# A change to a kernel

A Trainium2 kernel in raw Bass. Each change is traced through the code before it is run; then its result is given, and at the end why.

## The inputs

From the reference program:

~~~python
D_MODEL = 2048
BATCH = 1
SEQ = 256
DEPTH = 1
CHUNK = 64
Q_BLOCK = 128
ROPE_THETA = 10000.0
EPS = 1e-6
DA_HEADS = 8
DA_HEAD_DIM = 128
DA_V_DIM = 2 * DA_HEAD_DIM
DA_QK_WIDTH = DA_HEADS * 2 * DA_HEAD_DIM
DA_WIDTH = DA_HEADS * DA_V_DIM
RW_HEAD_DIM = 64
RW_HEADS = D_MODEL // RW_HEAD_DIM
RW_WIDTH = RW_HEADS * RW_HEAD_DIM
RW_DECAY_RANK = max(32, int(round(math.sqrt(D_MODEL) * 1.8 / 32)) * 32)
RW_AAA_RANK = max(32, int(round(math.sqrt(D_MODEL) * 1.8 / 32)) * 32)
RW_GATE_RANK = max(32, int(round(0.6 * D_MODEL ** 0.8 / 32)) * 32)
RW_GN_EPS = 1e-5 * RW_HEAD_DIM
RW_TOTAL = 3 * RW_WIDTH + RW_DECAY_RANK + RW_AAA_RANK + RW_GATE_RANK
D_FF = -(-8 * D_MODEL // (3 * 256)) * 256
OFF_DA_Q = 0
OFF_DA_K = OFF_DA_Q + DA_QK_WIDTH
OFF_DA_V = OFF_DA_K + DA_QK_WIDTH
OFF_RW = OFF_DA_V + DA_WIDTH
OFF_GATE = OFF_RW + RW_TOTAL
N_IN = OFF_GATE + 2 * D_MODEL
HEAD_DIM = 64
S5_CH = D_MODEL // 4
S5_GROUP = 16
S5_NG = S5_CH // S5_GROUP
S5_P = 64
NSA_KV = 4
def setup_inputs(seed=0):
    out = dict(first_inputs(seed))
    for name, value in second_inputs(seed + 1).items():
        if name != "x":
            out[name + "_2"] = value
    return out
def setup_inputs(seed=0):
    import zlib
    import numpy as np
    out = dict(_drawn_inputs(seed))
    spreads = {}
    factors = {'b_gate': 8.0,
     'rw_w_up': 4.356,
     'rw_k_k': 8.106,
     'rw_ln_b': 8.0,
     's5_lambda_re_2': 64.0,
     's5_lambda_im_2': 64.0,
     's5_log_dt_2': 64.0,
     's5_b_re_2': 64.0,
     's5_b_im_2': 64.0,
     's5_c_re_2': 64.0,
     's5_c_im_2': 64.0,
     's5_b_glu_2': 64.0,
     'nsa_cmp_pos_2': 35.389,
     'rel_bias_2': 6.234,
     'ffn_conv_b_2': 34.545,
     'ln_g_2': 8.275,
     'ln_b_2': 8.452}
    for name, (base, spread) in spreads.items():
        noise = np.random.default_rng([zlib.crc32(name.encode()), seed]).standard_normal(out[name].shape)
        drawn = base * np.exp(spread * noise) if base else spread * noise
        out[name] = __import__('jax').numpy.asarray(drawn.astype(out[name].dtype))
    for name, factor in factors.items():
        out[name] = (out[name] * factor).astype(out[name].dtype)
    return out
~~~

## The kernel

This version passes the check below. Parts that the changes do not touch are left out, as marked.

~~~python
import math
from contextlib import ExitStack
import numpy as np
import concourse.bass as bass
from concourse import mybir
F32 = mybir.dt.float32
ALU = mybir.AluOpType
ACT = mybir.ActivationFunctionType
AX = mybir.AxisListType
P = 128
D = 2048
T = 256
DB = D // P
D_FF = 5632
FB = D_FF // P
DA_HEADS = 8
# ... lines 17 to 21 left out
C = 64
# ... lines 23 to 30 left out
ARENA = 19328
RING = 4
SLOT = 16 * 256
# ... lines 34 to 47 left out
        self.name, self.units, self.slots, self.blocks, self.layout = name, units, slots, blocks, layout
        self.slot, self.bank, self.store = slot, bank, store
# ... lines 50 to 55 left out
    for name, units, slots, blocks, layout in STAGES:
# ... lines 57 to 59 left out
    out, at, loads, bank, store = {}, {}, [], 0, 0
    for name, u in ORDER:
        _, units, slots, blocks, layout = shape[name]
# ... lines 63 to 67 left out
        at[name, u] = (here, bank, store)
# ... lines 69 to 74 left out
PLAN, UNIT_AT, LOADS, N_SLOTS, N_STORED = plan()
RW_PACK = ["mu_r", "mu_k", "mu_v", "w0", "a0", "k_k", "k_a", "r_k", "ln_w", "ln_b"]
RW_PW = 4 * P + len(RW_PACK)
HALF_AT = {"AR": 0, "rows": 256, "GK": 640, "GBR": 896}
# ... lines 79 to 137 left out
NSA_CONST_W = _at
# ... lines 139 to 145 left out
def nsa_constants(c):
# ... lines 147 to 150 left out
    end = 16 * np.arange(15).reshape(1, 15, 1) + 31
# ... lines 152 to 157 left out
def build(nc, t_in, t_out):
    ctx = ExitStack()
    with ctx:
        def sb(name, shape):
            return ctx.enter_context(nc.sbuf_tensor(name, shape, F32))
# ... lines 163 to 165 left out
        def sem(name):
            if name not in sems:
                sems[name] = ctx.enter_context(nc.semaphore(name))
            return sems[name]
        ring = sb("weight_ring", [P, RING, SLOT])
        xT = sb("xT", [P, DB, T])
        hT = sb("hT", [P, DB, T])
        yT = sb("yT", [P, DB, T])
        ostage = sb("out_stage", [P, RING, 512])
        arena = sb("arena", [P, ARENA])
# ... lines 176 to 178 left out
        psg = [ctx.enter_context(nc.psum_tensor(f"product_bank{i}", [P, 512], F32)) for i in range(4)]
# ... lines 180 to 189 left out
        def carve(*widths, at=0):
            out = []
            for w in widths:
                out.append(arena[:, at:at + w])
                at += w
            assert at <= ARENA, at
            return out
        units = scratch("units", [N_STORED, P, 512])
# ... lines 198 to 203 left out
        w_ready = [sem(f"weight_slot{s}_ready") for s in range(RING)]
        w_used = sem("weight_slots_used")
        bank_free = [sem(f"product_bank{s}_free") for s in range(4)]
        stored = [sem(f"out_stage{s}_stored") for s in range(RING)]
        def stream_weights(sp):
            for n, home in enumerate(LOADS):
                if n >= RING:
                    sp.wait_ge(w_used, n - RING + 1)
                sp.dma_start(ring[:, n % RING, :], weights[home, :, :]).then_inc(w_ready[n % RING], 16)
        def run(steps):
            for _ in steps:
                pass
# ... lines 216 to 224 left out
        def chain(*parts):
            for part in parts:
                yield from part
        def groups(eng, st, peel=False):
            def over(body):
                first = 1 if (st.bank < 4 or st.slot < RING or peel) else 0
                if st.units % 4 or st.units // 4 - first < 2 or st.slots < 1:
                    for u in range(st.units):
                        body(0, u)
                    return
                for u in range(4 * first):
                    body(0, u)
                with eng.Fori(first, st.units // 4) as i:
                    for j in range(4):
                        body(i, j)
            return over
# ... lines 241 to 247 stand in the diff
            per_slot = max(1, int(1 / st.slots))
            slots = int(max(1, st.slots))
            def unit(i, j):
# ... lines 251 to 257 stand in the diff
                        pe.wait_ge(w_ready[s], 16 * slots * i + 16 * (q // RING + 1))
                    cols = 256 * per_slot
                    w = ring[:, s, 0:st.blocks * cols].rearrange("p (k n) -> p k n", n=cols)
                    w = w[:, :, (j % per_slot) * 256:(j % per_slot) * 256 + 256]
                    for half in range(2):
                        for k in range(st.blocks):
                            kk = n * st.blocks + k
                            if chunks > 1 and isinstance(i, int) and i == j == half == 0 and k % (DB // chunks) == 0:
                                pe.wait_ge(sem(ready), count - chunks + 1 + k // (DB // chunks))
                            if st.layout == "T":
                                lhs, rhs = w[:, k, half * P:half * P + P], src[:, kk, :]
                            else:
                                lhs, rhs = src[:, kk, half * P:half * P + P], w[:, k, :]
                            out = bank[:, half * T:half * T + T]
                            first = kk == 0 and (slots == 1 or half == 0)
                            mm = pe.matmul(out, lhs, rhs, start=first, stop=kk == slots * st.blocks - 1,
                                           skip_group_check=slots > 1)
                    if j % per_slot == per_slot - 1:
                        mm.then_inc(w_used, 1)
# ... lines 277 to 282 stand in the diff
            b, s = seq % 4, pos % RING
            wait(pe, bank_free[b], seq // 4)
            pe.wait_ge(w_ready[s], 16 * (pos // RING + 1))
            w = ring[:, s, :].rearrange("p (k n) -> p k n", n=256)
            for half in range(2):
                for k in range(16):
                    if st.layout == "T":
                        lhs, rhs = w[:, k, half * P:half * P + P], src[:, k, :]
                    else:
                        lhs, rhs = src[:, k, half * P:half * P + P], w[:, k, :]
                    mm = pe.matmul(psg[b][:, half * T:half * T + T], lhs, rhs, start=k == 0, stop=k == 15)
                    if k == 7 or (k == 15 and half == 0):
                        yield
            mm.then_inc(w_used, 1)
            yield
        def quarters(pe, name, src, ready=None, count=1):
            if ready:
                pe.wait_ge(sem(ready), count)
            for u in range(PLAN[name].units):
                yield from unit_quarters(pe, name, u, src)
        def unit_done(eng, st, i, j):
            slots, per_slot = int(max(1, st.slots)), max(1, int(1 / st.slots))
            eng.wait_ge(w_used, i * 4 * slots + st.slot + (j // per_slot + 1) * slots)
        def store_units(act, name):
            st = PLAN[name]
            def unit(i, j):
                b, o = (st.bank + j) % 4, (st.store + j) % RING
                unit_done(act, st, i, j)
                wait(act, stored[o], 16 * i + 16 * ((st.store + j) // RING))
                act.activation(ostage[:, o, :], psg[b][:, :], ACT.Copy).then_inc(bank_free[b], 1)
                act.wait_ge(bank_free[b], i + (st.bank + j) // 4 + 1)
                row = i * 4 + (st.store + j)
                act.dma_start(units[bass.ds(row, 1), :, :].rearrange("o p n -> p (o n)") if not isinstance(row, int)
                              else units[row, :, :], ostage[:, o, :]).then_inc(stored[o], 16)
            groups(act, st)(unit)
        def store_unit(act, name, u):
            pos, seq, row = UNIT_AT[name, u]
            b, o = seq % 4, row % RING
            act.wait_ge(w_used, pos + 1)
            wait(act, stored[o], 16 * (row // RING))
            act.activation(ostage[:, o, :], psg[b][:, :], ACT.Copy).then_inc(bank_free[b], 1)
            act.wait_ge(bank_free[b], seq // 4 + 1)
            act.dma_start(units[row, :, :], ostage[:, o, :]).then_inc(stored[o], 16)
# ... lines 326 to 336 left out
        def unit_stored(eng, name, u):
            row = UNIT_AT[name, u][2]
            eng.wait_ge(stored[row % RING], 16 * (row // RING + 1))
        def stage_stored(eng, name):
            for u in range(max(0, PLAN[name].units - RING), PLAN[name].units):
                unit_stored(eng, name, u)
        def load_inputs(pool):
            pool.dma_start(xT[:, :, :], t_in["xT"]).then_inc(sem("x_loaded"), 16)
# ... lines 345 to 347 left out
            pool.memset(small[:, 1:2], DA_EPS)
            pool.memset(small[:, 2:3], GN_EPS)
            pool.memset(small[:, 3:4], LN_EPS)
            pool.memset(small[:, 4:5], math.pi / 2).then_inc(sem("small_set"), 1)
# ... lines 352 to 375 stand in the diff
                mm = pe.matmul(bank[:, 0:T], const("ones_mean"), sq[:, b, :], start=b == 0, stop=b == DB - 1)
            mm.then_inc(sem("norm_sum"), 1)
        def unit_sums(pe, name, src, done):
            st = PLAN[name]
            per_slot = max(1, int(1 / st.slots))
            def add(u):
                b = (st.bank + u) % 4
                pe.wait_ge(bank_free[b], (st.bank + u) // 4 + 1)
                for n in (2 * u, 2 * u + 1):
                    mm = pe.matmul(pm[0][:, 0:T], const("ones_mean"), src[:, n, :], start=n == 0, stop=n == DB - 1)
                return mm
            def after(u):
                released = u // per_slot * per_slot
                for v in range(max(0, released - per_slot), released) if u % per_slot == 0 else ():
                    add(v)
                if u == st.units - 1:
                    for v in range(released, st.units):
# ... lines 393 to 404 stand in the diff
                for h in range(2):
                    n = 2 * u + h
                    act.activation(yT[:, n, :], psg[b][:, h * T:h * T + T], ACT.Identity,
                                   scale=norm_param(gain)[:, n:n + 1])
# ... lines 409 to 415 stand in the diff
            return r
        def pre_norm_dve(dve, tag, gain, done):
            r = reciprocal_dve(dve, tag)
            for ck in chunks_of:
                for b in range(ck.start, ck.stop):
                    last = dve.scalar_tensor_tensor(hT[:, b, :], xT[:, b, :], norm_param(gain)[:, b:b + 1], r,
                                                    ALU.mult, ALU.mult)
                last.then_inc(sem(done), 1)
        def post_norm_dve(dve, tag, done):
            r = reciprocal_dve(dve, tag)
            dve.tensor_tensor(yT[:, chunks_of[0], :], yT[:, chunks_of[0], :], bc_b(r), ALU.mult)
            for c, ck in enumerate(chunks_of):
                if c + 1 < NCK:
                    nx = chunks_of[c + 1]
                    dve.tensor_tensor(yT[:, nx, :], yT[:, nx, :], bc_b(r), ALU.mult)
                dve.drain()
                dve.tensor_tensor(xT[:, ck, :], xT[:, ck, :], yT[:, ck, :], ALU.add).then_inc(sem(done), 1)
        def ln_product_pe(pe, name, src, n, **kw):
            products(pe, name, src, after=unit_sums(pe, name, yT, "ln_mean"), **kw)
            squares_pe(pe, f"ln{n}", pm[1])
        def ln_act(act, n):
            squares_act(act, f"ln{n}", yT, "ln_centred", NCK * n)
            root_act(act, f"ln{n}", pm[1], 3)
            for c, ck in enumerate(chunks_of):
                act.wait_ge(sem("ln_scaled"), NCK * (n - 1) + c + 1)
                for b in range(ck.start, ck.stop):
                    last = act.activation(xT[:, b, :], yT[:, b, :], ACT.Identity, bias=norm_param(f"ln_b{n - 1}")[:, b:b + 1],
                                          scale=norm_param(f"ln_g{n - 1}")[:, b:b + 1])
# ... lines 444 to 450 stand in the diff
                unit_done(dve, st, 0, u)
                dve.scalar_tensor_tensor(yT[:, two, :], xT[:, two, :], ALPHA,
                                         psg[b][:, :].rearrange("p (h t) -> p h t", h=2), ALU.mult, ALU.add)\
                    .then_inc(bank_free[b], 1)
# ... lines 455 to 457 left out
            for ck in chunks_of:
                dve.tensor_tensor(yT[:, ck, :], yT[:, ck, :], bc_b(r), ALU.subtract).then_inc(sem("ln_centred"), 1)
            reciprocal_dve(dve, f"ln{n}")
            for ck in chunks_of:
                dve.tensor_tensor(yT[:, ck, :], yT[:, ck, :], bc_b(r), ALU.mult).then_inc(sem("ln_scaled"), 1)
        rw = {}
        (rw["wl"], rw["al"], rw["gl"], rw["pack"], rw["p"], rw["x"], rw["sg"], rw["a"], rw["kk"],
         rw["sq"], rw["nrm"], rw["cum"], rw["cumex"], rw["Pex"], rw["Pin"], rw["Pinv"], rw["kka"], rw["Bt"],
# ... lines 466 to 479 left out
        def rw1_pool(pool):
            pool.memset(rwx[:, :, :, 0:1], 0.0).then_inc(sem("rw_prev_zero"), 1)
            stage_stored(pool, "lora")
            pool.dma_start(arena[:, 4096:4096 + 512], row_of("lora", 0)).then_inc(sem("lora_loaded"), 16)
            pool.dma_start(rw["gl"], row_of("lora", 1)).then_inc(sem("lora_loaded"), 16)
            for b in range(RW_TILES):
# ... lines 486 to 488 left out
                got = sem(f"rw1_in{s}")
                pool.dma_start(rwp[:, s, :], t_in["rw_pack"][b, :, :]).then_inc(got, 16)
                for c in range(3):
                    u = 8 * c + b // 2
                    unit_stored(pool, "rkv", u)
                    pool.dma_start(rwx[:, s, c, 1:257], row_of("rkv", u)[:, (b % 2) * T:(b % 2) * T + T])\
                        .then_inc(got, 16)
# ... lines 496 to 499 left out
        def rw1_dve(dve):
# ... lines 501 to 503 left out
            for n, (buf, mu) in enumerate([(rw["wl"], "mu_wl"), (rw["al"], "mu_al"),
# ... lines 505 to 510 left out
                last = dve.scalar_tensor_tensor(buf, rw["d"], misc(mu), buf, ALU.mult, ALU.add)
            last.then_inc(sem("lora_mixed"), 1)
# ... lines 513 to 586 left out
        def rw1_act(act):
# ... lines 588 to 590 left out
            def keep_tile(i, s):
# ... lines 592 to 598 left out
                for par in range(2):
                    src = rw_L[s][64 * par:64 * par + 64, :].rearrange("p (u t) -> p u t", u=4)
                    act.dma_start(lu[row, par, :, :, :], src).then_inc(stored_, 16)
# ... lines 602 to 612 left out
                act.activation(rw["sq"], rw["kk"], ACT.Square).then_inc(sem("rw1_kk_sq"), 1)
# ... lines 614 to 683 left out
        def inv_dve(dve):
            all_kept(dve)
            L = inv_L.rearrange("p (s t) -> p s t", s=C)
            M = inv_M.rearrange("p (c t) -> p c t", c=C)
# ... lines 688 to 701 left out
        GT = 4
# ... lines 703 to 903 left out
        def da_pe(pe):
# ... lines 905 to 909 left out
            def head(i, s):
# ... lines 911 to 934 left out
                mm.then_inc(sem("attn_out"), 1)
# ... lines 936 to 943 left out
        def da_dve(dve):
# ... lines 945 to 952 left out
            def head(i, s):
# ... lines 954 to 968 left out
                S = da_s.rearrange("p (m n) -> p m n", m=2)
# ... lines 970 to 986 left out
                for qb, (a, z) in enumerate([(0, 256), (256, 384)]):
                    last = dve.scalar_tensor_tensor(da_p[:, a:z], S[:, 1, a:z], da_st[:, 12 + qb:13 + qb], da_t[:, a:z],
                                                    ALU.mult, ALU.add)
                last.then_inc(sem("attn_probs"), 1)
# ... lines 991 to 996 left out
                for e in range(2):
                    o = oaT[:, 2 * h + e, :] if isinstance(h, int) else \
                        arena[:, bass.ds(h * 512 + e * 256, 256)]
                    last = dve.scalar_tensor_tensor(o, pm[3][:, e * T:e * T + T], da_st[:, 14 + e:15 + e], da_r,
                                                    ALU.mult, ALU.mult)
                last.then_inc(sem("attn_head_done"), 1)
# ... lines 1003 to 1005 left out
        def da_act(act):
            act.wait_ge(sem("lam_sum"), 1)
            act.activation(da_st[:, 2:4], pm[0][:, 0:2], ACT.Exp).then_inc(sem("lam_exp"), 1)
            def head(i, s):
# ... lines 1010 to 1012 left out
                S = da_s.rearrange("p (m n) -> p m n", m=2)
                for qb, (a, z) in enumerate([(0, 256), (256, 384)]):
                    for m in range(2):
                        n = 2 * qb + m
                        act.activation(S[:, m, a:z], S[:, m, a:z], ACT.Exp, scale=float(P) ** -0.5,
                                       bias=da_st[:, 4 + n:5 + n], accum_out=da_st[:, 8 + n:9 + n])
# ... lines 1019 to 1021 left out
                act.activation(da_pt, pm[2][:, 0:384], ACT.Copy).then_inc(sem("attn_pt"), 1)
# ... lines 1023 to 1033 left out
        mixT = hT[:, :, :]
# ... lines 1035 to 1040 left out
        def branch_a_act(act):
            st = PLAN["branch_a"]
            act.wait_ge(w_used, PLAN["gates"].slot + 16)
            for u in range(8):
# ... lines 1045 to 1049 left out
                act.activation(mixT[:, 2 * u:2 * u + 2, :], psg[b][:, :].rearrange("p (h t) -> p h t", h=2), ACT.Copy)\
                    .then_inc(bank_free[b], 1)
                yield
            act.drain().then_inc(sem("branch_a_ready"), 1)
        def gates_dve(dve):
# ... lines 1055 to 1062 left out
            dve.tensor_tensor(mixT, mixT, gates[:, 0:16, :], ALU.mult)
            dve.wait_ge(sem("gates_open"), 2)
            st = PLAN["branch_b"]
            for u in range(8):
                b = (st.bank + u) % 4
                unit_done(dve, st, 0, u)
                mix = mixT[:, 2 * u:2 * u + 2, :]
                g = gates[:, 16 + 2 * u:16 + 2 * u + 2, :]
                dve.tensor_tensor(g, psg[b][:, :].rearrange("p (h t) -> p h t", h=2), g, ALU.mult).then_inc(bank_free[b], 1)
                dve.drain()
                dve.tensor_tensor(mix, mix, g, ALU.add)
            dve.drain().then_inc(sem("mix_ready"), 1)
        def gates_act(act):
            for w in range(2):
                g = gates[:, 16 * w:16 * w + 16, :]
# ... lines 1078 to 1114 stand in the diff
        ST = 16
        (s5_u, s5_Er, s5_Ei, s5_x, s5_q, s5_w, _, s5_more) = carve(1024, 4096, 4096, 2048, 16 * 24, 2048, 4608, 1024)
        s5_t = yT.rearrange("p b t -> p (b t)")
        s5q = s5_q.rearrange("p (n b) -> p n b", b=16)
        s5_BC = [half[:, n:n + 512] for half in (s5_t[:, 2048:3072], s5_more) for n in (0, 512)]
        s5_wglu = s5_w.rearrange("p (k n) -> p k n", k=4)
        uT = s5_u.rearrange("p (b t) -> p b t", b=4)
        s5yT, s5zT = hT[:, 8:12, :], hT[:, 12:16, :]
# ... lines 1123 to 1125 left out
        def q5(name):
            return s5q[:, SQ.index(name), :]
        def s5_pool(pool):
            pool.wait_ge(sem("block1_done"), NCK)
# ... lines 1130 to 1139 left out
        def s5_angles_act(act):
            act.wait_ge(sem("block1_done"), NCK)
# ... lines 1142 to 1159 left out
        def s5_dve(dve):
# ... lines 1161 to 1241 left out
            for i in range(ST):
# ... lines 1243 to 1250 left out
                stt(xi5, pi, col("cr"), xi5, ALU.mult, ALU.add).then_inc(sem("s5_in_read"), 1)
# ... lines 1252 to 1268 left out
                S = s5_t[:, 3072 + 512 * (i % 2):3072 + 512 * (i % 2) + 512]
# ... lines 1270 to 1288 left out
        def s5_pe(pe):
# ... lines 1290 to 1298 left out
            def outputs(i):
# ... lines 1300 to 1303 left out
                S = s5_t[:, 3072 + 512 * (i % 2):3072 + 512 * (i % 2) + 512]
# ... lines 1305 to 1417 left out
        NH, NG, NCMP = 16, 4, 15
        (n_q, n_kd, n_v, n_kcs, n_bias, n_BC, n_g, n_oc) = carve(2048, 2048, 1024, 2 * 1028, 768, 480, 96, NSA_CONST_W)
        at = 2048 + 2048 + 1024 + 2056 + 768 + 480 + 96 + NSA_CONST_W
# ... lines 1421 to 1550 left out
        def nsa_act(act):
# ... lines 1552 to 1578 left out
            for h in range(NH):
# ... lines 1580 to 1590 left out
                act.activation(hT[r, 8 + b, :], bank[0][r, 0:256], ACT.Copy).then_inc(sem("attn_head_done"), 1)
        def nsa_dve(dve):
# ... lines 1593 to 1603 left out
            for h in range(NH):
# ... lines 1605 to 1638 left out
                for qb in range(2):
                    v = n_cs[:, 16 * qb:16 * qb + 15]
                    last = dve.tensor_scalar(v, v, n_st[:, 28 + qb:29 + qb], None, ALU.mult)
                last.then_inc(sem("attn_probs"), 1)
# ... lines 1643 to 1646 left out
        def xa_pool(pool):
            stage_stored(pool, "xq")
            pool.wait_ge(sem("ln_done"), NCK)
            for n in range(2):
                for dst, name in ((x_q, "xq"), (x_k, "mem_k"), (x_v, "mem_v")):
                    pool.dma_start(dst[:, 512 * n:512 * n + 512], row_of(name, n)).then_inc(sem("xa_in"), 16)
        def xa_pe(pe):
            pe.wait_ge(sem("xa_in"), 96)
            for h in range(XH):
                q, k = x_q[:, h * T:h * T + T], x_k[:, h * T:h * T + T]
                for qb in range(2):
                    mm = pe.matmul(pm[h][:, qb * T:qb * T + T], q[:, qb * P:qb * P + P], k, start=True, stop=True)
                mm.then_inc(sem("attn_scores"), 1)
            def turn(h):
                x_s, x_pt, x_st = x_bufs[h]
                pe.wait_ge(sem("attn_probs"), XA_AT + h + 1)
                for kb in range(2):
                    for qb in range(2):
                        mm = pe.transpose(psg[h][:, kb * T + qb * P:kb * T + qb * P + P],
                                          x_s[:, qb * T + kb * P:qb * T + kb * P + P], const("identity"))
                mm.then_inc(sem("attn_turned"), 1)
            def output(h):
# ... lines 1669 to 1671 left out
                for kb in range(2):
                    mm = pe.matmul(pm[h][:, 0:T], v[:, h // 2, kb, (h % 2) * P:(h % 2) * P + P],
                                   x_pt[:, kb * T:kb * T + T], start=kb == 0, stop=kb == 1)
                mm.then_inc(sem("attn_out"), 1)
# ... lines 1676 to 1680 left out
        def xa_act(act):
            sc = float(P) ** -0.5
            def exponentials(h):
                x_s, x_pt, x_st = x_bufs[h]
                act.wait_ge(sem("attn_max"), XA_SOFT_AT + h + 1)
                for qb in range(2):
                    act.activation(x_s[:, qb * T:qb * T + T], pm[h][:, qb * T:qb * T + T], ACT.Exp, scale=sc,
                                   bias=x_st[:, 2 + qb:3 + qb], accum_out=x_st[:, 4 + qb:5 + qb])
                act.drain().then_inc(sem("attn_exp"), 1)
            def turned(h):
                x_s, x_pt, x_st = x_bufs[h]
                act.wait_ge(sem("attn_turned"), XA_SOFT_AT + h + 1)
                act.activation(x_pt, psg[h][:, :], ACT.Copy).then_inc(sem("attn_pt"), 1)
# ... lines 1694 to 1696 left out
            for h in range(XH):
# ... lines 1698 to 1702 left out
                act.activation(xoT[:, h, :], pm[h][:, 0:T], ACT.Copy).then_inc(sem("attn_head_done"), 1)
        def xa_dve(dve):
# ... lines 1705 to 1711 left out
            for h in range(XH):
# ... lines 1713 to 1718 left out
                for qb in range(2):
                    v = x_s[:, qb * T:qb * T + T]
                    last = dve.tensor_scalar(v, v, x_st[:, 4 + qb:5 + qb], None, ALU.mult)
                last.then_inc(sem("attn_probs"), 1)
        CV_AT = FB * T
        (cv_p, cv_u, cv_t, cv_g) = carve(352, 4 * 516, 2 * 512, 2 * 256, at=CV_AT)
        cvu = cv_u.rearrange("p (s h t) -> p s h t", s=4, h=2)
        cvt = cv_t.rearrange("p (s h t) -> p s h t", s=2, h=2)
        cvg = cv_g.rearrange("p (s t) -> p s t", s=2)
# ... lines 1728 to 1783 stand in the diff
        RW1_LEAD, DA_LEAD, RW2_LEAD = 4, 14, 6
        def beside_rw1(n):
            return 2
        def beside_da(n):
            return 2 + (n % 5 in (1, 3))
        def beside_rw2(n):
            return 1
        INV_FIRST = 0.2
        def inverse_steps(n):
            done = lambda m: max(0, round((C - 1) * (INV_FIRST + (1 - INV_FIRST) * m / (5 * DA_HEADS)) ** (1 / 3)))
            return done(n + 1) - done(n)
# ... lines 1795 to 1806 left out
        def _(sp):
# ... lines 1808 to 1811 left out
        def _(pool):
# ... lines 1813 to 1823 left out
            pool.wait_ge(sem("ln_done"), 3 * NCK)
            pool.dma_start(t_out, xT[:, :, :]).then_inc(sem("out_written"), 16)
            pool.wait_ge(sem("out_written"), 16)
        @block.tensor
        def _(pe):
            pe.wait_ge(sem("consts_loaded"), 16)
            squares_pe(pe, "mix_pre", pm[0])
            products(pe, "lora", hT, ready="mix_in", count=NCK, chunks=NCK)
            for name, u in RKV_GROUPS[0]:
                run(unit_quarters(pe, name, u, hT))
            dense = chain(*(unit_quarters(pe, name, u, hT) for group in RKV_GROUPS[1:] + HEAD_GROUPS for name, u in group),
                          quarters(pe, "gates", hT),
                          quarters(pe, "branch_a", oaT, ready="attn_head_done", count=DA_HEADS))
            beside(dense, rw1_pe(pe), beside_rw1, RW1_LEAD)
            beside(dense, da_pe(pe), beside_da, DA_LEAD)
# ... lines 1839 to 1848 stand in the diff
            weave(chain(*(quarters(pe, name, xT) for name in SECOND)), beside_s5(s5_pe(pe), sb_pe(pe)), beside_mixers)
            nsa_pe(pe)
            ln_product_pe(pe, "out2", hT, 1)
# ... lines 1852 to 1859 stand in the diff
            squares_act(act, "mix_pre", xT, "x_loaded", 16)
            root_act(act, "mix_pre", pm[0], 0)
            store_units(act, "lora")
            for name, u in RKV_GROUPS[0]:
                store_unit(act, name, u)
            dense = chain(*(unit_store_quarters(act, name, u) for group in RKV_GROUPS[1:] + HEAD_GROUPS for name, u in group),
                          store_quarters(act, "gates"), branch_a_act(act))
            beside(dense, rw1_act(act), beside_rw1, RW1_LEAD)
            beside(dense, da_act(act), beside_da, DA_LEAD)
# ... lines 1869 to 1880 stand in the diff
            s5_angles_act(act)
            store_units(act, "u5")
            weave(chain(*(store_quarters(act, name) for name in SECOND)), beside_s5(s5_act(act), sb_act(act)), beside_mixers)
            nsa_act(act)
# ... lines 1885 to 1891 left out
        def _(dve):
# ... lines 1893 to 1895 left out
            run(rw1_dve(dve))
            inverse, first = inv_dve(dve), round((C - 1) * INV_FIRST ** (1 / 3))
            for _ in range(first):
                next(inverse)
# ... lines 1900 to 1905 stand in the diff
            post_norm_dve(dve, "ffn_post", "block1_done")
            run(beside_s5(s5_dve(dve), sb_dve(dve)))
            nsa_dve(dve)
            ln_dve(dve, 1, "out2")
# ... lines 1910 to 1912 left out
            ln_dve(dve, 3, "down2")
def slots_of(w, blocks, cols=256):
    rows, n = w.shape
    parts = rows // (P * blocks)
    s = w.reshape(parts, blocks, P, n // cols, cols).transpose(3, 0, 2, 1, 4)
    s = s.reshape(parts * (n // cols), P, blocks * cols)
# ... lines 1919 to 1925 left out
def second_parts(i, interleave):
    w = i["w_in_2"][0]
    cols = {"u5": (0, 512), "sqk": (512, 1536), "sv": (1536, 2048), "nq": (2048, 3072), "nkc": (3072, 3584)}
    parts = {n: slots_of(w[:, a:b], 16) for n, (a, b) in cols.items()}
# ... lines 1930 to 1972 left out
def lay_out(i):
# ... lines 1974 to 1978 left out
    parts = {
# ... lines 1980 to 2039 left out
~~~

## The check

Each version is built for the chip and then run in the instruction-level simulator with its race detector on. The run must end, and the outputs must be finite and agree with the reference within bounds. A version can fail by a data race, a semaphore race, a deadlock, NaN or inf, wrong values, a read of memory that it has not written, or a refusal by the build. The simulator fills memory that was never written with NaN and refuses most reads of bytes that still belong to an earlier tile.

## Change 1, to the kernel above

~~~diff
--- before.py
+++ after.py
@@ -241,7 +241,7 @@
         def wait(eng, s, value):
             if not isinstance(value, int) or value > 0:
                 eng.wait_ge(s, value)
-        def products(pe, name, src, ready=None, count=1, chunks=1, after=None):
+        def products(pe, name, src, ready=None, count=1, chunks=1, after=None, parts=None):
             st = PLAN[name]
             if ready and chunks == 1:
                 pe.wait_ge(sem(ready), count)
@@ -251,7 +251,11 @@
                 b = (st.bank + j) % 4
                 bank = psg[b]
                 wait(pe, bank_free[b], i + (st.bank + j) // 4)
+                if isinstance(i, int) and i == 0 and j < 2 and st.bank in SEVENS_END:
+                    pe.wait_ge(bank_free[(b + 2) % 4], (st.bank + j - 2) // 4 + 1)
                 for n in range(slots):
+                    if parts and isinstance(i, int) and i == j == 0:
+                        pe.wait_ge(sem(parts), st.blocks * (n + 1))
                     q = st.slot + (j // per_slot) * slots + n
                     s = q % RING
                     if j % per_slot == 0:
@@ -277,6 +281,94 @@
                 if after:
                     after(j)
             groups(pe, st, peel=chunks > 1 or after is not None)(unit)
+        SEVENS = ("ffn_in", "up2")
+        SEVENS_END = [PLAN[n].bank + PLAN[n].units for n in SEVENS]
+        def pair_of(name, u):
+            end = PLAN[name].bank + PLAN[name].units
+            pair = (1 - end % 4 // 2 + PLAN[name].units - 1 - u) % 2
+            return psg[2 * pair], psg[2 * pair + 1]
+        def weight_blocks(pos):
+            w = ring[:, pos % RING, :].rearrange("p (j two n) -> p j two n", two=2, n=256)
+            return w[:, :, 0, 0:P], w[:, :, 0, P:2 * P], w[:, :, 1, 0:P], w[:, :, 1, P:2 * P]
+        def source_blocks(src):
+            a = src.rearrange("p (j two) (h t) -> p j two h t", two=2, h=2)
+            return a[:, :, 0, 0, :], a[:, :, 1, 0, :], a[:, :, 0, 1, :], a[:, :, 1, 1, :]
+        def sums_of(v):
+            return [v[:, DB // 2 * P * n:DB // 2 * P * (n + 1)].rearrange("p (j t) -> p j t", t=P) for n in range(3)]
+        def combined_source(v):
+            flat = v.rearrange("p b t -> p (b t)").rearrange("p (s j t) -> p s j t", s=4, t=P)
+            return [flat[:, n, :, :] for n in range(4)]
+        def combine_source_dve(dve, name, src, into):
+            A11, A12, A21, A22 = source_blocks(src)
+            S1, S3, S2, S4 = combined_source(into)
+            done = sem(f"{name}_source_combined")
+            dve.tensor_tensor(S1, A21, A22, ALU.subtract).then_inc(done, 1)
+            dve.tensor_tensor(S3, A11, A21, ALU.subtract).then_inc(done, 1)
+            dve.drain()
+            dve.tensor_tensor(S2, S1, A11, ALU.subtract).then_inc(done, 1)
+            dve.drain()
+            dve.scalar_tensor_tensor(S4, S2, -1.0, A12, ALU.mult, ALU.subtract).then_inc(done, 1)
+        def sum_weights_dve(dve, name, u, into):
+            pos = UNIT_AT[name, u][0]
+            B11, B12, B21, B22 = weight_blocks(pos)
+            s1, s2, s4 = sums_of(into)
+            if u >= 2:
+                dve.wait_ge(w_used, UNIT_AT[name, u - 2][0] + 1)
+            dve.wait_ge(w_ready[pos % RING], 16 * (pos // RING + 1))
+            dve.tensor_tensor(s1, B11, B12, ALU.add)
+            dve.drain()
+            dve.tensor_tensor(s2, s1, B22, ALU.add)
+            dve.tensor_tensor(B12, B12, B22, ALU.add)
+            dve.drain()
+            dve.tensor_tensor(s4, s2, B21, ALU.add).then_inc(sem(f"{name}_weights_summed"), 1)
+        def unit_sevens(pe, name, u, src, sums, combined, ready=None, count=0):
+            pos, seq, _ = UNIT_AT[name, u]
+            X, Y = pair_of(name, u)
+            if u < 2:
+                for b in (psg.index(X), psg.index(Y)):
+                    wait(pe, bank_free[b], (PLAN[name].bank - b + 3) // 4)
+            else:
+                pe.wait_ge(bank_free[(seq - 2) % 4], (seq - 2) // 4 + 1)
+            pe.wait_ge(w_ready[pos % RING], 16 * (pos // RING + 1))
+            pe.wait_ge(sem(f"{name}_weights_summed"), u + 1)
+            B11, B12, B21, B22 = weight_blocks(pos)
+            A11, A12, A21, A22 = source_blocks(src)
+            s1, s2, s4 = sums_of(sums)
+            S1, S3, S2, S4 = combined_source(combined)
+            got = sem(f"{name}_source_combined")
+            for n, (bank, at, lhs, rhs) in enumerate([
+                    (Y, 2, B11, A11), (X, 0, B21, A12), (Y, 0, s4, A22), (Y, 1, s1, S1),
+                    (X, 3, B12, S3), (X, 1, s2, S2), (X, 2, B22, S4)]):
+                if n >= 3:
+                    if u == 0:
+                        pe.wait_ge(got, n - 2)
+                for j in range(DB // 2):
+                    if ready and n == 0 and j % 2 == 0:
+                        pe.wait_ge(sem(ready), count - NCK + 1 + j // 2)
+                    mm = pe.matmul(bank[:, at * P:at * P + P], lhs[:, j, :], rhs[:, j, :], start=n < 2 and j == 0,
+                                   stop=j == DB // 2 - 1, skip_group_check=True)
+                if n == 0:
+                    mm.then_inc(sem(f"{name}_first"), 1)
+                yield
+            mm.then_inc(w_used, 1)
+        def copy_first_act(act, name, u, into):
+            act.wait_ge(sem(f"{name}_first"), u + 1)
+            act.activation(into, pair_of(name, u)[1][:, 2 * P:3 * P], ACT.Copy).then_inc(sem(f"{name}_first_copied"), 1)
+        def recombine_dve(dve, name, u, first, u2, t_u3, left, right):
+            pos, seq, _ = UNIT_AT[name, u]
+            X, Y = pair_of(name, u)
+            halves = lambda v: v.rearrange("p (h t) -> p h t", h=2)
+            twice = lambda v: v.unsqueeze(1).to_broadcast([P, 2, P])
+            dve.wait_ge(w_used, pos + 1)
+            dve.wait_ge(sem(f"{name}_first_copied"), u + 1)
+            dve.tensor_tensor(u2, X[:, P:2 * P], first, ALU.add)
+            dve.tensor_tensor(left[:, 0:P], X[:, 0:P], first, ALU.add)
+            dve.drain()
+            dve.tensor_tensor(halves(t_u3), halves(X[:, 2 * P:4 * P]), twice(u2), ALU.add)
+            dve.drain()
+            dve.tensor_tensor(left[:, P:2 * P], t_u3[:, P:2 * P], Y[:, 0:P], ALU.add).then_inc(sem(f"{name}_left"), 1)
+            dve.tensor_tensor(halves(right), twice(Y[:, P:2 * P]), halves(t_u3), ALU.subtract)\
+                .then_inc(bank_free[seq % 4], 1)
         def unit_quarters(pe, name, u, src):
             st = PLAN[name]
             pos, seq, _ = UNIT_AT[name, u]
@@ -352,24 +444,25 @@
         NCK = 4
         NB = DB // NCK
         chunks_of = [slice(NB * c, NB * c + NB) for c in range(NCK)]
-        def norm_space():
-            sq, r = carve(DB * T, T, at=11264)
+        NORM_AT = {"mix_post": 0, "ffn_pre": 0}
+        def norm_space(tag):
+            sq, r = carve(DB * T, T, at=NORM_AT.get(tag, 11264))
             return sq.rearrange("p (b t) -> p b t", b=DB), r
         def bc_b(v, n=NB):
             return v.unsqueeze(1).to_broadcast([P, n, T])
         TURN = {n: k + 1 for k, n in enumerate(["mix_pre", "mix_post", "ffn_pre", "ffn_post", "ln1", "ln2", "ln3"])}
         SQUARES_AT = {n: NCK * k for k, n in enumerate(["mix_pre", "ffn_pre", "ln1", "ln2", "ln3"])}
         def squares_act(act, tag, src, ready, count):
-            sq, r = norm_space()
+            sq, r = norm_space(tag)
             for c, ck in enumerate(chunks_of):
                 act.wait_ge(sem(ready), count - NCK + 1 + c if ready != "x_loaded" else 16)
                 act.activation(sq[:, ck, :], src[:, ck, :], ACT.Square).then_inc(sem("norm_squares"), 1)
         def root_act(act, tag, bank, eps_col):
-            sq, r = norm_space()
+            sq, r = norm_space(tag)
             act.wait_ge(sem("norm_sum"), TURN[tag])
             act.activation(r, bank[:, 0:T], ACT.Sqrt, bias=small[:, eps_col:eps_col + 1]).then_inc(sem("norm_root"), 1)
         def squares_pe(pe, tag, bank):
-            sq, r = norm_space()
+            sq, r = norm_space(tag)
             for b in range(DB):
                 if b % NB == 0:
                     pe.wait_ge(sem("norm_squares"), SQUARES_AT[tag] + b // NB + 1)
@@ -393,12 +486,12 @@
                         last = add(v)
                     last.then_inc(sem(done), 1)
             return after
-        def post_norm_pe(pe, name, src, ready):
-            sq, r = norm_space()
-            products(pe, name, src, ready=ready, after=unit_sums(pe, name, sq, "norm_sum"))
-        def scaled_into_y(act, name, gain):
+        def post_norm_pe(pe, name, src, tag, **kw):
+            sq, r = norm_space(tag)
+            products(pe, name, src, after=unit_sums(pe, name, sq, "norm_sum"), **kw)
+        def scaled_into_y(act, name, gain, tag):
             st = PLAN[name]
-            sq, r = norm_space()
+            sq, r = norm_space(tag)
             for u in range(st.units):
                 b = (st.bank + u) % 4
                 unit_done(act, st, 0, u)
@@ -409,7 +502,7 @@
                 act.activation(sq[:, 2 * u:2 * u + 2, :], psg[b][:, :].rearrange("p (h t) -> p h t", h=2),
                                ACT.Square).then_inc(bank_free[b], 1)
         def reciprocal_dve(dve, tag):
-            sq, r = norm_space()
+            sq, r = norm_space(tag)
             dve.wait_ge(sem("norm_root"), TURN[tag])
             dve.reciprocal(r, r)
             dve.drain()
@@ -444,7 +537,7 @@
                 last.then_inc(sem("ln_done"), 1)
         def ln_dve(dve, n, name):
             st = PLAN[name]
-            sq, r = norm_space()
+            sq, r = norm_space(f"ln{n}")
             for u in range(st.units):
                 b = (st.bank + u) % 4
                 two = slice(2 * u, 2 * u + 2)
@@ -1078,37 +1171,35 @@
                 act.wait_ge(sem("gates_biased"), w + 1)
                 act.activation(g, g, ACT.Sigmoid).then_inc(sem("gates_open"), 1)
         fT = arena[:, 0:FB * T].rearrange("p (b t) -> p b t", b=FB)
-        silu = carve(4 * T, at=16384)[0].rearrange("p (s t) -> p s t", s=4)
+        FB_AT = FB * T
+        ffn_sums = [arena[:, FB_AT + 3072 * n:FB_AT + 3072 * n + 3072] for n in range(2)]
+        ffn_out_of = [carve(T, T, P, P, at=FB_AT + 6144 + n * 768) for n in range(2)]
+        ffn_t = carve(T, at=FB_AT + 6144 + 2 * 768)[0]
+        def ffn_pe(pe):
+            for u in range(PLAN["ffn_in"].units):
+                run(unit_sevens(pe, "ffn_in", u, hT, ffn_sums[u % 2], yT, ready=None if u else "ffn_in", count=NCK))
         def ffn_act(act):
-            st = PLAN["ffn_in"]
-            def unit(i, j):
-                b = (st.bank + j) % 4
-                unit_done(act, st, i, j)
-                u = 4 * i + j
-                if not (isinstance(u, int) and u < 4):
-                    act.wait_ge(sem("ffn_mul"), u - 3)
-                act.activation(silu[:, j % 4, :], psg[b][:, 0:T], ACT.Silu).then_inc(sem("ffn_silu"), 1)
-            for u in range(4):
-                unit(0, u)
-            with act.Fori(1, st.units // 4) as i:
-                for j in range(4):
-                    unit(i, j)
+            for u in range(PLAN["ffn_in"].units):
+                left, right, first, u2 = ffn_out_of[u % 2]
+                if u >= 2:
+                    act.wait_ge(bank_free[UNIT_AT["ffn_in", u - 2][1] % 4], UNIT_AT["ffn_in", u - 2][1] // 4 + 1)
+                copy_first_act(act, "ffn_in", u, first)
+                act.wait_ge(sem("ffn_in_left"), u + 1)
+                act.activation(left, left, ACT.Silu).then_inc(sem("ffn_silu"), 1)
+        def ffn_sums_dve(dve):
+            for u in range(2):
+                sum_weights_dve(dve, "ffn_in", u, ffn_sums[u])
         def ffn_dve(dve):
             st = PLAN["ffn_in"]
-            def unit(i, j):
-                b = (st.bank + j) % 4
-                dve.wait_ge(sem("ffn_silu"), 4 * i + j + 1)
-                u = 4 * i + j
-                dst = fT[:, u, :] if isinstance(u, int) else arena[:, bass.ds(u * T, T)]
-                dve.tensor_tensor(dst, silu[:, j % 4, :], psg[b][:, T:2 * T], ALU.mult)
-                dve.drain().then_inc(bank_free[b], 1)
-                dve.nop().then_inc(sem("ffn_mul"), 1)
-            for u in range(4):
-                unit(0, u)
-            with dve.Fori(1, st.units // 4) as i:
-                for j in range(4):
-                    unit(i, j)
-            dve.drain().then_inc(sem("ffn_ready"), 1)
+            combine_source_dve(dve, "ffn_in", hT, yT)
+            for u in range(st.units):
+                left, right, first, u2 = ffn_out_of[u % 2]
+                recombine_dve(dve, "ffn_in", u, first, u2, ffn_t, left, right)
+                if u + 2 < st.units:
+                    sum_weights_dve(dve, "ffn_in", u + 2, ffn_sums[u % 2])
+                dve.wait_ge(sem("ffn_silu"), u + 1)
+                dve.drain()
+                dve.tensor_tensor(fT[:, u, :], left, right, ALU.mult).then_inc(sem("ffn_mul"), 1)
         def mem_pool(pool):
             pool.wait_ge(w_used, PLAN["ffn_in"].slot + PLAN["ffn_in"].units)
             pool.dma_start(hT[:, :, :], t_in["memT"]).then_inc(sem("mem_loaded"), 16)
@@ -1728,56 +1819,57 @@
         def conv_pool(pool):
             pool.wait_ge(sem("ln_done"), 2 * NCK)
             pool.dma_start(cv_p, t_in["conv"]).then_inc(sem("conv_in"), 16)
+        up_sums = [carve(3072, at=15616)[0], yT.rearrange("p b t -> p (b t)")[:, 0:3072]]
+        up_first = carve(P, P, at=18688)
+        up_u2, up_t = carve(P, T, at=18944)
+        def up_pe(pe):
+            for u in range(PLAN["up2"].units):
+                run(unit_sevens(pe, "up2", u, xT, up_sums[u % 2], hT, ready=None if u else "ln_done", count=2 * NCK))
         def conv_act(act):
-            st = PLAN["up2"]
             act.wait_ge(sem("conv_zero"), 1)
-            def unit(i, j):
-                u = 4 * i + j
-                b = (st.bank + j) % 4
-                unit_done(act, st, i, j)
-                if not (isinstance(u, int) and u < 4):
-                    act.wait_ge(sem("conv_read"), u - 3)
-                act.activation(cvu[:, j % 4, :, 2:258], psg[b][:, :].rearrange("p (h t) -> p h t", h=2), ACT.Copy)\
-                    .then_inc(bank_free[b], 1)
+            act.wait_ge(sem("conv_in"), 16)
+            for u in range(PLAN["up2"].units):
+                seq = UNIT_AT["up2", u][1]
+                col = lambda h, k: cv_p[:, 8 * u + 4 * h + k:8 * u + 4 * h + k + 1]
+                if u >= 2:
+                    act.wait_ge(bank_free[(seq - 2) % 4], (seq - 2) // 4 + 1)
+                copy_first_act(act, "up2", u, up_first[u % 2])
+                U, V = cvu[:, u % 4, :, :], cvt[:, u % 2, :, :]
+                if u >= 2:
+                    act.wait_ge(sem("conv_mul"), u - 1)
+                act.wait_ge(bank_free[seq % 4], seq // 4 + 1)
+                for h in range(2):
+                    last = act.activation(V[:, h, :], U[:, h, 2:258], ACT.Identity, scale=col(h, 2), bias=col(h, 3))
+                last.then_inc(sem("conv_first_tap"), 1)
                 act.wait_ge(sem("conv_done"), u + 1)
-                act.activation(cvg[:, j % 2, :], cvt[:, j % 2, 1, :], ACT.Gelu_apprx_tanh).then_inc(sem("conv_gelu"), 1)
-            for u in range(4):
-                unit(0, u)
-            with act.Fori(1, st.units // 4) as i:
-                for j in range(4):
-                    unit(i, j)
+                act.activation(cvg[:, u % 2, :], V[:, 1, :], ACT.Gelu_apprx_tanh).then_inc(sem("conv_gelu"), 1)
         def conv_dve(dve):
             st = PLAN["up2"]
+            sum_weights_dve(dve, "up2", 0, up_sums[0])
             dve.wait_ge(sem("ln_done"), 2 * NCK)
+            combine_source_dve(dve, "up2", xT, hT)
+            sum_weights_dve(dve, "up2", 1, up_sums[1])
             dve.memset(cvu[:, :, :, 0:2], 0.0).then_inc(sem("conv_zero"), 1)
             dve.wait_ge(sem("conv_in"), 16)
-            def unit(i, j):
-                u = 4 * i + j
-                b = (st.bank + j) % 4
-                dve.wait_ge(bank_free[b], i + (st.bank + j) // 4 + 1)
-                col = lambda h, k: cv_p[:, 8 * u + 4 * h + k:8 * u + 4 * h + k + 1] if isinstance(u, int) else \
-                    arena[:, bass.ds(u * 8 + (CV_AT + 4 * h + k), 1)]
-                U, V = cvu[:, j % 4, :, :], cvt[:, j % 2, :, :]
-                for h in range(2):
-                    dve.tensor_scalar(V[:, h, :], U[:, h, 2:258], col(h, 2), col(h, 3), ALU.mult, ALU.add)
-                dve.drain()
-                for h in range(2):
-                    dve.scalar_tensor_tensor(V[:, h, :], U[:, h, 1:257], col(h, 1), V[:, h, :], ALU.mult, ALU.add)
-                dve.drain()
-                for h in range(2):
-                    last = dve.scalar_tensor_tensor(V[:, h, :], U[:, h, 0:256], col(h, 0), V[:, h, :], ALU.mult, ALU.add)
-                dve.drain().then_inc(sem("conv_done"), 1)
-                dve.nop().then_inc(sem("conv_read"), 1)
+            def product(u):
                 dve.wait_ge(sem("conv_gelu"), u + 1)
-                dst = fT[:, u, :] if isinstance(u, int) else arena[:, bass.ds(u * T, T)]
-                dve.tensor_tensor(dst, V[:, 0, :], cvg[:, j % 2, :], ALU.mult)
-                dve.drain()
-            for u in range(4):
-                unit(0, u)
-            with dve.Fori(1, st.units // 4) as i:
-                for j in range(4):
-                    unit(i, j)
-            dve.drain().then_inc(sem("conv_ready"), 1)
+                dve.tensor_tensor(fT[:, u, :], cvt[:, u % 2, 0, :], cvg[:, u % 2, :], ALU.mult).then_inc(sem("conv_mul"), 1)
+            for u in range(st.units):
+                col = lambda h, k: cv_p[:, 8 * u + 4 * h + k:8 * u + 4 * h + k + 1]
+                U, V = cvu[:, u % 4, :, :], cvt[:, u % 2, :, :]
+                recombine_dve(dve, "up2", u, up_first[u % 2], up_u2, up_t, U[:, 0, 2:258], U[:, 1, 2:258])
+                if u:
+                    product(u - 1)
+                if u + 2 < st.units:
+                    sum_weights_dve(dve, "up2", u + 2, up_sums[u % 2])
+                dve.drain()
+                dve.wait_ge(sem("conv_first_tap"), u + 1)
+                for k in (1, 0):
+                    for h in range(2):
+                        last = dve.scalar_tensor_tensor(V[:, h, :], U[:, h, k:k + T], col(h, k), V[:, h, :], ALU.mult, ALU.add)
+                    dve.drain()
+                dve.nop().then_inc(sem("conv_done"), 1)
+            product(st.units - 1)
         block = ctx.enter_context(nc.Block())
         RKV_GROUPS = [[("rkv", 8 * c + t) for c in range(3)] for t in range(8)]
         HEAD_GROUPS = [[("qk", h), ("qk", 8 + h), ("v", h)] for h in range(DA_HEADS)]
@@ -1839,10 +1931,10 @@
             beside(dense, rw2_pe(pe), beside_rw2, RW2_LEAD)
             run(dense)
             products(pe, "branch_b", obT, ready="rw2_group_done", count=RW_TILES // GT)
-            post_norm_pe(pe, "out", mixT, "mix_ready")
+            post_norm_pe(pe, "out", mixT, "mix_post", ready="mix_ready")
             squares_pe(pe, "ffn_pre", pm[0])
-            products(pe, "ffn_in", hT, ready="ffn_in", count=NCK, chunks=NCK)
-            post_norm_pe(pe, "ffn_out", fT, "ffn_ready")
+            ffn_pe(pe)
+            post_norm_pe(pe, "ffn_out", fT, "ffn_post", parts="ffn_mul")
             products(pe, "mem_k", hT, ready="mem_loaded", count=16)
             products(pe, "mem_v", hT)
             products(pe, "u5", xT, ready="block1_done", count=NCK, chunks=NCK)
@@ -1852,8 +1944,8 @@
             products(pe, "xq", xT, ready="ln_done", count=NCK, chunks=NCK)
             xa_pe(pe)
             ln_product_pe(pe, "xo", xoT, 2, ready="attn_head_done", count=XA_AT + XH)
-            products(pe, "up2", xT, ready="ln_done", count=2 * NCK, chunks=NCK)
-            ln_product_pe(pe, "down2", fT, 3, ready="conv_ready")
+            up_pe(pe)
+            ln_product_pe(pe, "down2", fT, 3, parts="conv_mul")
         @block.scalar
         def _(act):
             act.wait_ge(sem("small_set"), 1)
@@ -1869,12 +1961,12 @@
             beside(dense, rw2_act(act), beside_rw2, RW2_LEAD)
             run(dense)
             gates_act(act)
-            scaled_into_y(act, "out", "g_mix_post")
+            scaled_into_y(act, "out", "g_mix_post", "mix_post")
             root_act(act, "mix_post", pm[0], 0)
             squares_act(act, "ffn_pre", xT, "x_mixed", NCK)
             root_act(act, "ffn_pre", pm[0], 0)
             ffn_act(act)
-            scaled_into_y(act, "ffn_out", "g_ffn_post")
+            scaled_into_y(act, "ffn_out", "g_ffn_post", "ffn_post")
             root_act(act, "ffn_post", pm[0], 0)
             store_units(act, "mem_k")
             store_units(act, "mem_v")
@@ -1900,6 +1992,7 @@
             weave(inverse, da_dve(dve), inverse_steps)
             run(rw2_dve(dve))
             gates_dve(dve)
+            ffn_sums_dve(dve)
             post_norm_dve(dve, "mix_post", "x_mixed")
             pre_norm_dve(dve, "ffn_pre", "g_ffn_pre", "ffn_in")
             ffn_dve(dve)
~~~

### Trace

1. The diff, hunk by hunk.
 - `products` gains `parts`, and an extra `bank_free` wait for `j < 2` when `st.bank in SEVENS_END`.
 - New seven-product helpers touch ring slots, pairs of `psg` banks, and the semaphores `_source_combined`, `_weights_summed`, `_first`, `_first_copied`, `_left`.
 - `norm_space(tag)` moves mix_post and ffn_pre to arena 0; `post_norm_pe`, `scaled_into_y` and `ln_dve` pass tags.
 - The FFN is rewritten with `ffn_sums`, `ffn_out_of`, `ffn_t`; sources are combined in `yT`.
 - up2/conv is rewritten with `up_sums`, `up_first`, `up_u2`, `up_t`; sources are combined in `hT`, and the first tap moves to ACT.
 - The engine programs call the new functions; `ffn_sums_dve` runs before `post_norm_dve`.

2. Space. `FB_AT` = 44*256 = 11264. FFN: 11264 + 6144 = 17408, + 1536 = 18944, + 256 = 19200. up2: 15616 + 3072 = 18688, + 256 = 18944, + 128 + 256 = 19328. `ARENA` is 19328 words, so the last is an exact fit. The conv buffers end at 11264 + 352 + 2064 + 1024 + 512 = 15216, below 15616. No overlap there.

3. Is the algebra right? Even k blocks carry index 1 and odd ones index 2 in both `weight_blocks` and `source_blocks`. With M1 = A11B11 and M6 = S2·s2, `u2` = M1 + M6. The lower left is u2 + S3(B12+B22) + A22·s4. Expanding S2 = A21-A22-A11 against B11+B12+B22, all B12 and B22 terms cancel and A21B11 + A22B21 remains. The right side is `Y1 - (X2+u2)` and `Y1 - (X3+u2)`, with S4 = A11+A22-A21-A12; these give A11B12+A12B22 and A21B12+A22B22. The signs are right.

4. PSUM flags. `start=n < 2 and j == 0` clears Y at n = 0 and X at n = 1. The Trainium skill's PSUM page says a start clears the whole bank's bits and later matmuls overwrite where the bit is clear. Y columns 0 and 1 and X columns 3, 1, 2 are each first touched after the clear. Every DVE op in `recombine_dve` has one PSUM tensor input, since `first` is an SBUF copy. Both points close.

5. Bank turnover. For u >= 2 the wait names `seq - 2`, the previous user of that pair. For u < 2, `(bank - b + 3) // 4` counts the earlier sequence numbers on b. At the end, take end % 4 = 0: the last unit has pair 1. The next stage's j = 0 uses bank 0 and waits for end-2; j = 1 waits for end-1, which also covers banks 2 and 3 later in PE order. With end % 4 = 2, the last pair is 0, j = 0 uses bank 2 and waits for end-2, and j = 2 follows the j = 1 wait. It holds.

6. Ring slots. `sum_weights_dve` waits `w_ready[pos % RING]`, adds in place into B12 after a drain, and increments after a second drain. PE waits `_weights_summed` u+1, and the stream reloads only after `w_used`. For u = 0, 1 ahead of `post_norm_dve`, the loads need only out's products, which need ACT but no later DVE work. No cycle is formed.

7. `parts`: PE waits `st.blocks * (n + 1)` at the first unit. The blocks over all slots total 44, and `ffn_mul` and `conv_mul` each receive 44 increments. The first unit covers all of fT for later units. No starvation.

8. Moved norm buffers: ffn_pre `sq` occupies 0..4096 and `r` 4096..4352. `fT[:, 0, :]` is written by DVE after `norm_sum` was met, so PE has finished reading `sq`; `r` is read only earlier on DVE, with a `dve.drain()` before `fT` overwrites it. Closed.

9. Y while ACT copies. PE raises `_first` at n = 0 and at n = 2 writes Y again: `(Y, 0, s4, A22)`. ACT reads `pair_of(name, u)[1][:, 2 * P:3 * P]`. Does PE wait for `_first_copied` before n = 2? The loop's only inner wait after n = 0 is `pe.wait_ge(got, n - 2)` for n >= 3 and u == 0. Nothing orders the ACT read against the PE writes at n = 2 and 3 on the same bank and quadrants. The columns are disjoint, but the skill's PSUM page says any two engines on one bank and quadrant collide, disjoint columns included. Eight X matmuls at n = 1 only give time. This is an unordered bank access.

10. The start of `ffn_dve`. The DVE program runs `pre_norm_dve(dve, "ffn_pre", "g_ffn_pre", "ffn_in")`, whose last ops write `hT[:, 12..15, :]` and end with `last.then_inc(sem(done), 1)`. The next DVE instruction is `dve.tensor_tensor(S1, A21, A22, ALU.subtract)` with A21 and A22 views of `hT`. Is there a drain or a wait between? `combine_source_dve` begins with that op; its first `dve.drain()` comes after S3. `ffn_dve` before the change began with a wait on `ffn_silu`, and that wait is gone. DVE never waits on `ffn_in` itself. So S1 reads hT block 15, odd, second token half, with the write not ordered before it. The skill's VectorE page says queue order does not make a same-engine read-after-write safe. The surrounding code drains before each such dependence, as after `dve.reciprocal(r, r)`. This happens once, on every schedule.

11. The same place in conv: `dve.wait_ge(sem("ln_done"), 2 * NCK)` precedes the combine, and ACT wrote xT, so it is ordered. `up_sums[1]` in yT is also written after that wait. Within `recombine_dve` each dependent pair has a drain, and the FFN product follows `dve.wait_ge(sem("ffn_silu"), u + 1)` and a drain. In conv the drain precedes the taps, and `conv_first_tap` orders ACT's write of V. These close.

12. Weighing. The deciding fault is the undrained hT read in step 10, certain by program order; the unordered ACT read of bank Y in step 9 is the second and is met a little later. Both are accesses with no ordering, and the values would probably come out right. The forecast is a data race report at the first source combination of ffn_in.

Verdict before the run: it fails with a data race (chance of passing: 10 in 100).

### Result

The version failed with a data race.

~~~text
RaceCondition: Single-core race (core 0)
READ(hT) without proper synchronization with prior op WRITE(hT) which is DVE instruction #963, but this READ is only synchronized with DVE instructions through #962.
Prior Instruction I-18737 : DVE TensorScalarPtr out=[dt.float32@hT_set:[[4096, 128], [1, 256]]] in=[dt.float32@xT_set:[[4096, 128], [1, 256]], dt.float32@params_set+32:[[290, 128], [1, 1]], dt.float32@arena_set+4096:[[19328, 128], [1, 256]]] op0=AluOpType.mult reverse0=False op1=AluOpType.mult reverse1=False apply_transpose=False is_tensor_scalar_addr=False is_scalar_tensor_tensor=True is_tensor_tensor_scan=False negate_second_output=False 
Current Instruction I-18753 : DVE TensorTensor out=[dt.float32@yT_set:[[4096, 128], [1, 1024]]] in=[dt.float32@hT_set+128:[[4096, 128], [512, 8], [1, 128]], dt.float32@hT_set+384:[[4096, 128], [512, 8], [1, 128]]] op=AluOpType.subtract  update:S[ffn_in_source_combined]++1
~~~

## Trying a fix

Step 10 found it: DVE's hT write #963 is covered only through #962 when I-18753 subtracts hT+128 and hT+384. The message names block 0, at offset 0, not block 15. A drain before the combination must separate them; step 9's bank access also gets a PE wait.

~~~diff
--- before.py
+++ after.py
@@ -340,4 +340,6 @@
                     (Y, 2, B11, A11), (X, 0, B21, A12), (Y, 0, s4, A22), (Y, 1, s1, S1),
                     (X, 3, B12, S3), (X, 1, s2, S2), (X, 2, B22, S4)]):
+                if n == 2:
+                    pe.wait_ge(sem(f"{name}_first_copied"), u + 1)
                 if n >= 3:
                     if u == 0:
@@ -1192,4 +1194,5 @@
         def ffn_dve(dve):
             st = PLAN["ffn_in"]
+            dve.drain()
             combine_source_dve(dve, "ffn_in", hT, yT)
             for u in range(st.units):
~~~

The drain completes all sixteen hT writes before the first source subtraction. The new PE wait keeps the second use of bank Y behind ACT's copy. ACT needs `_first` of this unit and work on earlier units, so no cycle is visible, and `u + 1` matches one copy per unit. The main risk is a further race in left-out arena uses that this first failure hid. Chance of passing: 77 in 100.

The patched version passed the check.

The run confirms that the added `dve.drain()` cures the reported race. The version was not run on a chip. The two edits ran together, so no run tested either alone. By the code the PE wait on `_first_copied` puts ACT's read of Y before PE's writes at n = 2 and 3, and it gives up their overlap with that copy. Raising `_first` after Y's last product, with Y's three products issued first and the start flags and the `got` waits moved to match, would also separate them.

## Why change 1 failed

The deciding rule is in the VectorE page of the Trainium skill: issue order on one engine does not order a read after a write. Before the change DVE did not read hT here. PE did, behind `ffn_in`, and `ffn_dve` opened with a wait on `ffn_silu`.

Harm on a chip is unclear. The skill's measured stale reads concern the directly preceding op, and one intervening DVE op removes them. That shields block 0 but not block 15 by that rule. Block 15 is read last in S1, so staleness there is not shown (not run).

The trace in hindsight. The forecast was right. Step 10 decided it: `combine_source_dve` "begins with that op; its first `dve.drain()` comes after S3". It singled out block 15, while the message names block 0; all sixteen writes were undrained.

The runs do not settle step 9: the first stopped at the hT race, and the patched version already held the PE wait. By the code the step holds. ACT reads Y after `_first` while PE may write Y at n = 2 and 3. The next writer of that pair waits for `bank_free`, which DVE gives only after `_first_copied`.

Step 7's total of 44 blocks over the slots rests on left-out stage shapes. Step 8 did not check the mix_post half of the move.

To carry over. When a change makes an engine read a buffer that it wrote itself, look for a drain, or a wait that covers the last write, between that write and the new first read; a semaphore that only another engine waits on does not by itself order the writer's own read.
